# A change to a kernel

A Trainium2 kernel in raw Bass. Each change is traced through the code before it is run; then its result is given, and at the end why.

## The inputs

From the reference program:

~~~python
D_MODEL = 1024
BATCH = 1
SEQ = 1024
DEPTH = 1
SSD_HEADS = 8
SSD_HEAD_DIM = 64
SSD_INNER = SSD_HEADS * SSD_HEAD_DIM
SSD_GROUPS = 2
SSD_STATE = 128
SSD_CONV = 4
SSD_CHUNK = 128
SSD_XBC = SSD_INNER + 2 * SSD_GROUPS * SSD_STATE
DT_MIN = 0.001
DT_MAX = 0.1
MLA_HEADS = 8
MLA_NOPE = 64
MLA_ROPE = 32
MLA_QK = MLA_NOPE + MLA_ROPE
MLA_V = 64
MLA_Q_RANK = 256
MLA_KV_RANK = 128
MLA_INNER = MLA_HEADS * MLA_V
ROPE_THETA = 10000.0
ATTN_BLOCK = 128
MAX_POS_OFFSET = 4096
D_MIX = SSD_INNER + MLA_INNER
IN_SPLITS = (SSD_INNER, SSD_XBC, SSD_HEADS, MLA_Q_RANK, MLA_KV_RANK, MLA_ROPE)
D_IN_PROJ = sum(IN_SPLITS)
MOE_GROUPS = 4
MOE_EXPERTS_PER_GROUP = 8
MOE_EXPERTS = MOE_GROUPS * MOE_EXPERTS_PER_GROUP
MOE_TOP_K = 2
MOE_FF = 256
N_MOD = 6
EPS = 1e-6
kernel_name = "hymba_ssd_mla_hmoe_block"
~~~

The reference program's inputs, by name, type and shape:

~~~text
x: float32 [1, 1024, 1024]
c: float32 [1, 1024]
positions: int32 [1, 1024]
ada_w: float32 [1, 1024, 6144]
ada_b: float32 [1, 6144]
pre_norm_mix: float32 [1, 1024]
post_norm_mix: float32 [1, 1024]
pre_norm_ffn: float32 [1, 1024]
post_norm_ffn: float32 [1, 1024]
w_in: float32 [1, 1024, 1960]
conv_w: float32 [1, 4, 1024]
conv_b: float32 [1, 1024]
dt_bias: float32 [1, 8]
a_log: float32 [1, 8]
d_skip: float32 [1, 8]
ssd_norm: float32 [1, 512]
q_norm: float32 [1, 256]
w_uq: float32 [1, 256, 8, 96]
kv_norm: float32 [1, 128]
w_ukv: float32 [1, 128, 8, 128]
mla_out_norm: float32 [1, 512]
w_out: float32 [1, 1024, 1024]
w_group_router: float32 [1, 1024, 4]
b_group_router: float32 [1, 4]
w_expert_router: float32 [1, 1024, 32]
b_expert_router: float32 [1, 4, 8]
w_gate: float32 [1, 32, 1024, 256]
w_up: float32 [1, 32, 1024, 256]
w_down: float32 [1, 32, 256, 1024]
~~~

## The kernel

This version passes the check below. Parts that the changes do not touch are left out, as marked.

~~~python
import math
from contextlib import ExitStack
import numpy as np
import concourse.bass as bass
from concourse import mybir
F32 = mybir.dt.float32
BF16 = mybir.dt.bfloat16
I32 = mybir.dt.int32
ALU = mybir.AluOpType
ACT = mybir.ActivationFunctionType
AX_X = mybir.AxisListType.X
P = 128
# ... lines 13 to 18 left out
def hybrid_block(nc, x, c, positions, ada_w, ada_b, pre_norm_mix, post_norm_mix, pre_norm_ffn,
# ... lines 20 to 22 left out
    _, T, D = x.shape
    NT = T // P
    KC = D // P
# ... lines 26 to 28 left out
    IN_SSD = ssd_norm.shape[1]
# ... lines 30 to 32 left out
    RQ, MH, QK = w_uq.shape[1:]
# ... lines 34 to 39 left out
    QC = RQ // P
    REST = H + RQ + RKV + ROPE
    NG, EPG = b_expert_router.shape[1:]
    E = NG * EPG
    FF = w_gate.shape[3]
    FC = FF // P
    PAD = TAPS - 1
    HALF = 512
# ... lines 48 to 50 left out
    with ctx:
# ... lines 52 to 54 left out
        def keep(name, shape, dt=F32):
# ... lines 56 to 59 left out
        ident = keep("ident", [P, P])
# ... lines 61 to 66 left out
        SPENT = at[0]
# ... lines 68 to 70 left out
        G2 = keep("G2", [P, D])
# ... lines 72 to 76 left out
        FRONT = at[0]
# ... lines 78 to 96 left out
        stat = keep("stat", [P, 8, NT])
        rstd = keep("rstd", [P, 8, NT])
# ... lines 99 to 105 left out
        HT = P // 2
        RING = 6
        NTILE = (E + 2 * T // HT) // 2
        assert 2 * NTILE <= P
        idx_i = keep("idx_i", [P, NTILE], I32)
        dst_i = keep("dst_i", [P, NTILE], I32)
        v_tab = keep("v_tab", [P, 2, NT])
        wts = keep("wts", [P, 2, NT])
        free_i = keep("free_i", [P, E], I32)
        pair_i = keep("pair_i", [P, 2], I32)
        tok_id = keep("tok_id", [P, NT])
        REGION = at[0]
        def place(name, off, shape, dt=F32):
            return nc.alloc_sbuf_tensor_at(name, shape, dt, offset=REGION + off)
        W_IN_B = KC * w_in.shape[2] * 4
        R_A = 0
        R_HT = W_IN_B
        R_X = R_HT + KC * T * 4
        R_Z = R_X + (NCT * (T + PAD) * 4 + 31) // 32 * 32
        R_U = R_Z + NT * IN_SSD * 4
        LAT = REST - H
        R_S = R_U + NT * LAT * 4
        R_END = R_S + 24576
# ... lines 129 to 145 left out
        junk = place("junk", R_END, [P, D])
# ... lines 147 to 189 left out
        y_rows = nc.dram_tensor("y_rows", [2 * T, D], F32).ap()
        x2_rows = nc.dram_tensor("x2_rows", [T, D], F32).ap()
# ... lines 192 to 201 left out
        LANE = HT
        front = lambda name, off, shape: nc.alloc_sbuf_tensor_at(name, shape, F32, offset=FRONT + off)
        logits = front("logits", 0, [P, NT, NG + E])
        both = front("both", 1152, [P, NT, E])
        before = front("before", 2176, [P, NT, E])
        lm, cand = (front(f"lm{i}", 3200 + 128 * i, [P, E]) for i in range(2))
        g_max = front("top0", 3584, [P, NT])
        code = front("code", 3680, [P, 1])
        g_code, g_mask = (front(f"g_code{i}", 3712 + 32 * i, [P, NG]) for i in range(2))
        rev = front("rev", 3776, [P, E])
        rank, high, lane = (front(f"rank{i}", 3904 + 64 * i, [P, 2, NT]) for i in range(3))
        g_ex = front("g_ex", 4096, [P, NT, NG])
# ... lines 214 to 219 stand in the diff
        lane_v = place("lane_v", R_A + 24576, [P, 2, NT - 1, LANE])
        lane_last = place("lane_last", R_A + 86016, [P, 2, LANE])
        h2_diag = place("h2_diag", R_A + 86016 + 2 * LANE * 4, [P, P])
        picked = place("picked", R_S + 20480, [P, 2, NT, E])
        prod = place("prod", R_S + 22528, [P, 2, NT, E])
        half_oh = place("half_oh", R_S + 12288, [P, 2, NT, 2 * NTILE])
# ... lines 226 to 232 stand in the diff
        assert 4 * T <= 2 ** 23 and T & (T - 1) == 0
        HID_BANK = (4, 7)
        assert FF == FC * P and FC == len(HID_BANK)
        W_OFF = [R_A + 32768, R_A + 57344, R_A + 112640, R_A + 88064, R_A, R_A + 137216]
        assert len(W_OFF) == RING and all(o % 32 == 0 for o in W_OFF) and E * 4 == 128
        UNIT = 8
        SLOT = (2 * KC + 4 * FC) * FF // UNIT
        ring = place("ring", R_A, [P, (R_END + 4096) // (4 * UNIT), UNIT])
# ... lines 241 to 268 stand in the diff
            first_copied first_turned first_small ada_row_loaded rows_loaded c_ready ada_step acc_ready mod1_ready mod_rows_ready
            mod_summed sq_done rstd_done xn_done xT_done hT_act hT_dve unit_done unit_act unit_dve z_done z_read
            rest_done rest_read conv_done conv_silu consts_T consts_read angle_done trig_done c_sq_done
            w_up_loaded kpe_step kpe_spread cn_done cT_done cT_read rope_step kn_done kn_act kn_dve qn_done qn_act qn_dve
# ... lines 273 to 275 left out
            ssd_xds ssd_prevd ssd_y ssd_offr fold_pool fold_pe fold_dve w_out_loaded ssd_ysum y_sq_done cat_done catT_done catT_act catT_dve yo_done
            yo_sq y_out x_res_loaded0 x_res_loaded1 x2_done x2_sq h2_half h2_done h2_stored0 h2_stored1 h2T_done
# ... lines 278 to 285 stand in the diff
            first_loaded0 first_loaded1 first_loaded3 first_loaded4 first_loaded5 first_loaded6 first_loaded7 first_copied first_turned
            c_ready ada_step acc_ready mod1_ready mod_rows_ready mod_summed sq_done xn_done xT_done hT_act
# ... lines 288 to 311 left out
        QUAD = NT // 2
# ... lines 313 to 327 left out
        def _(sp):
# ... lines 329 to 368 left out
            for k in range(QC):
                sp.dma_start(uq_nope[:, k, :, :], uq_v[:, k, :, 0:NOPE]).then_inc(S["w_up_loaded"], 16)
                sp.dma_start(uq_pe[:, k, :, :], uq_v[:, k, :, NOPE:]).then_inc(S["w_up_loaded"], 16)
            sp.dma_start(uk_nope[:, :, :], w_ukv[0][:, :, 0:NOPE]).then_inc(S["w_up_loaded"], 16)
            sp.dma_start(uv_w[:, :, :], w_ukv[0][:, :, NOPE:]).then_inc(S["w_up_loaded"], 16)
# ... lines 374 to 377 left out
            for i, t_ in enumerate((G1, B2, A2, G2)):
                sp.dma_start(t_[:, :], rows(mod_out[i // 2, i % 2 * D:(i % 2 + 1) * D])).then_inc(S["ada_row_loaded"], 16)
            sp.wait_ge(S["cn_done"], NT)
# ... lines 381 to 386 stand in the diff
            pool_steps[0] += 1
            if more is None:
                pool.tensor_scalar(rstd[:, q:q + n, t], stat[:, q:q + n, t], EPS, None, ALU.add).then_inc(S["pool_step"], 1)
            else:
                pool.tensor_scalar(rstd[:, q:q + n, t], stat[:, q:q + n, t], more, EPS, ALU.add, ALU.add).then_inc(S["pool_step"], 1)
            pool.wait_ge(S["pool_step"], pool_steps[0])
            pool.tensor_tensor(rstd[:, q:q + n, t], rstd[:, q:q + n, t], minus_half[:, 0:n], ALU.pow)\
                .then_inc(S[done], 1)
        @block.gpsimd
        def _(pool):
            def link(ins):
                pool_steps[0] += 1
                ins.then_inc(S["pool_step"], 1)
# ... lines 400 to 417 left out
            pool.affine_select(out=causal_b[:, :], in_=causal_b[:, :], pattern=[[-1, P]], compare_op=ALU.is_ge,
                               fill=NEG, base=0, channel_multiplier=1).then_inc(S["masks_made"], 1)
# ... lines 420 to 431 left out
            pool.tensor_copy(k_rep[:, :, :, :], k_pe[:, :, :].unsqueeze(2).to_broadcast([P, NT, P // ROPE, ROPE]))\
                .then_inc(S["kpe_spread"], 1)
            pool.wait_ge(S["cn_done"], NT)
            for h in range(1, MH, 2):
# ... lines 436 to 441 stand in the diff
                pool.tensor_copy(kT[h][pe_rows(h), :], kT[h % 2][pe_rows(h), :]).then_inc(S["kpe_copied"], 1)
            f = lambda t: t[:, :, :]
            pool.wait_ge(S["kpe_copied"], MH - 2)
            link(pool.tensor_tensor(f(dt_x), dt_raw[:, :, :], dtb[:, :].unsqueeze(1).to_broadcast([P, NT, H]), ALU.add))
# ... lines 446 to 460 left out
            link(pool.tensor_tensor(f(dt_all), f(dt_r), f(dt_m), ALU.add))
# ... lines 462 to 467 stand in the diff
                link(pool.tensor_tensor(fold[:, :, :], v[:, :].rearrange("p (j k) -> p k j", k=KC), ident[:, :].unsqueeze(1).to_broadcast([P, KC, P]), ALU.mult))
# ... lines 469 to 481 left out
        def _(act):
# ... lines 483 to 486 left out
            def mean_square(t):
# ... lines 488 to 490 left out
                act.activation(junk[:, :], x_in[t][:, :], ACT.Square, scale=D ** -0.5,
                               accum_out=stat[:, 0, t:t + 1]).then_inc(S["sq_done"], 1)
# ... lines 493 to 538 left out
            def latent_T(t):
                act.wait_ge(S["cT_done"], t + 1)
                cols, b = slice(t * P, (t + 1) * P), latent_bank(t)
                for k in range(QC):
                    act.activation(cT[:, k, cols], BANK[b][:, k * P:(k + 1) * P], ACT.Copy, scale=qn_col[:, k:k + 1])
                act.activation(cT[:, QC, cols], BANK[b][:, QC * P:RKC * P], ACT.Copy,
                               scale=kvn_col[:, :]).then_inc(S["cT_read"], 1)
            for t in range(NT):
# ... lines 547 to 555 left out
                act.activation(junk[:, 0:RQ], u2[:, t, 0:RQ], ACT.Square, scale=RQ ** -0.5,
                               accum_out=stat[:, 1, t:t + 1]).then_inc(S["c_sq_done"], 1)
                act.activation(junk[:, RQ:RQ + RKV], u2[:, t, RQ:RQ + RKV], ACT.Square, scale=RKV ** -0.5,
                               accum_out=stat[:, 2, t:t + 1]).then_inc(S["c_sq_done"], 1)
# ... lines 560 to 1103 left out
        ROUND = float(2 ** 23)
        FAR = 1.5 * ROUND
        STEPS = 23
        def gather(pool, n):
            pool.indirect_dma_start(x_g[n % 2][:, :], None, h2_rows,
                                    bass.IndirectOffsetOnAxis(ap=idx_i[:, n:n + 1], axis=0),
                                    bounds_check=T - 1, oob_is_err=False).then_inc(S[f"xg_loaded{n % 2}"], 16)
# ... lines 1111 to 1126 left out
        def out_parts(t):
            lo, hi = sorted(out_banks(t))
# ... lines 1129 to 1131 left out
        with nc.Block() as block:
            @block.sync
            def _(sp):
# ... lines 1135 to 1184 left out
                def landed(e):
                    for part in "wud":
                        sp.wait_ge(S[f"{part}_loaded{e % RING}"], 16 * (e // RING + 1))
                        sp.sem_inc(S[f"{part}_ready"], 1)
                def last_step(e):
                    return sp.value_load(free_i[0:1, e:e + 1], min_val=1, max_val=NTILE)
                for e in range(RING - 2):
# ... lines 1192 to 1200 stand in the diff
                    used = last_step(e - RING)
                    sp.wait_ge(S["gate_done"], used)
                    sp.wait_ge(S["near_gu_act"], used)
                    load_gate(sp, e, r)
                    sp.wait_ge(S["gu_done"], used)
                    sp.wait_ge(S["near_gu_dve"], used)
                    load_up(sp, e, r)
                    sp.wait_ge(S["dn_done"], used)
# ... lines 1209 to 1236 stand in the diff
                    pool.sem_clear(S[name])
                pool.wait_ge(S["cums_exp"], 1)
# ... lines 1239 to 1256 left out
                for t in range(-3, NT):
# ... lines 1258 to 1266 left out
                    if tile(t):
                        inverse_root(pool, 6, t, S["x2_sq"], t + 1, 1, "rstd_x2")
                    if 0 < t + 3 < NT - 1:
                        carried(t + 3)
                for u in range(2):
# ... lines 1272 to 1301 stand in the diff
                pe.wait_ge(S["adt_done"], 1)
# ... lines 1303 to 1306 left out
                pe.matmul(BANK[5][:, 0:NG + E], ones[:, :], fold_r[:, 0, :], start=True, stop=True).then_inc(S["fold_pe"], 1)
                def busy(bank, n):
                    for _ in range(n):
                        pe.matmul(BANK[bank][:, 0:P], ident[:, :], ones[:, :], start=True, stop=True)
# ... lines 1311 to 1544 left out
                def down(n, w):
# ... lines 1546 to 1553 left out
                    for j in range(D // HALF):
                        for k in range(FC):
                            if j == 0 and k:
                                pe.wait_ge(S["th_read"], FC * n + k + 1)
# ... lines 1558 to 1561 left out
                    last.then_inc(S["dn_done"], 1)
                def run(lo, hi):
                    tokens_T(lo, True)
                    tokens_T(lo, False)
                    if lo == 0:
                        pe.wait_ge(S["pairs_made"], 1)
                    nxt = pair(lo)
                    for n in range(lo, hi):
# ... lines 1570 to 1574 left out
                        hidden_T(n)
                        if n + 1 < hi:
# ... lines 1577 to 1593 stand in the diff
                act.activation(dec_in[:, :, :], acs[:, :, :], ACT.Exp)
                act.activation(dec_all[:, :, :], tot[:, :, :], ACT.Exp)
                act.activation(dec_out[:, :, :], dec_out[:, :, :], ACT.Exp).then_inc(S["cums_exp"], 1)
                def b_of(ch):
# ... lines 1598 to 1600 left out
                    act.activation(b_tok[ch % 2][:, :], BANK[1][:, 0:G * P], ACT.Copy).then_inc(S["ssd_b"], 1)
# ... lines 1602 to 1605 left out
                def y_squares(t):
# ... lines 1607 to 1610 left out
                    act.activation(junk[:, 0:INNER], y_mla[:, t, :], ACT.Square, scale=INNER ** -0.5,
                                   accum_out=stat[:, 4, t:t + 1]).then_inc(S["y_sq_done"], 1)
                    act.wait_ge(S["ssd_y"], t + 1)
                    act.wait_ge(S["y_sq_done"], 2 * t + 1)
                    act.activation(junk[:, 0:IN_SSD], zs[:, t, :], ACT.Square, scale=IN_SSD ** -0.5,
                                   accum_out=stat[:, 3, t:t + 1]).then_inc(S["y_sq_done"], 1)
# ... lines 1617 to 1623 left out
                def out_square(t):
# ... lines 1625 to 1628 left out
                    for cols, banked in out_parts(t):
                        last = act.activation(junk[:, cols], banked, ACT.Square, scale=D ** -0.5,
                                              accum_out=stat[:, 1 if cols.start else 5, t:t + 1])
                    last.then_inc(S["yo_sq"], 1)
                def x2_square(t):
# ... lines 1634 to 1636 left out
                    act.activation(junk[:, :], x2[t % 2][:, :], ACT.Square, scale=D ** -0.5,
                                   accum_out=stat[:, 6, t:t + 1]).then_inc(S["x2_sq"], 1)
# ... lines 1639 to 1676 left out
                for j in range(2):
# ... lines 1678 to 1681 left out
                    if j == 0:
                        act.wait_ge(S["h2_sum"], 1)
                        act.wait_ge(S["h2_stored1"], 16 * (NT // 2 - 1))
                        act.activation(h2[1][:, :], PS[:, 6:8, :].rearrange("p a n -> p (a n)"), ACT.Copy).then_inc(S["h2_done"], 1)
                act.wait_ge(S["route_act"], 1)
                act.activation(g_ex[:, :, :], g_ex[:, :, :], ACT.Exp).then_inc(S["router_exp"], 1)
                act.wait_ge(S["route_act"], 2)
                act.activation(e2[:, :], e2[:, :], ACT.Exp).then_inc(S["router_exp"], 1)
# ... lines 1690 to 1711 stand in the diff
                def nearer(n, w, need):
                    act.wait_ge(S["w_ready"], need)
# ... lines 1714 to 1716 left out
                    act.activation(near_gu[:, 0, 0:half], w[:, 0:half], ACT.Copy).then_inc(S["near_half"], 1)
                    act.activation(near_gu[:, 0, half:], w[:, half:2 * half], ACT.Copy).then_inc(S["near_gu_act"], 1)
                    act.wait_ge(S["u_ready"], need)
                    act.sem_inc(S["u_here"], 1)
                def nearer_down(n, w, need):
                    act.wait_ge(S["d_ready"], need)
                    act.sem_inc(S["d_here"], 1)
                    if n:
                        act.wait_ge(S["dn_done"], n)
                    act.activation(near_dn[0][:, :], w[:, 2 * KC * FF + 0 * D:2 * KC * FF + 1 * D], ACT.Copy).then_inc(S["near_dn_act"], 1)
                def run(lo, hi):
                    if lo == 0:
                        act.wait_ge(S["pairs_made"], 1)
                    src = source(lo)
                    nearer(lo, *src)
                    nearer_down(lo, *src)
                    tx(lo)
                    for n in range(lo, hi):
# ... lines 1735 to 1763 stand in the diff
                    step_dve[0] += 1
                    ins.then_inc(S["dve_step"], 1)
# ... lines 1766 to 1776 left out
                dve.tensor_tensor(rb_row[:, :], BANK[5][:, 0:NG + E], rb_row[:, :], ALU.add).then_inc(S["fold_dve"], 1)
# ... lines 1778 to 1818 left out
                def state_of(ch):
                    dve.wait_ge(S["ssd_state"], ch + 1)
                    if ch:
                        dve.wait_ge(S["ssd_prevd"], ch)
                        dve.wait_ge(S["ssd_off"], ch)
                        ins = dve.tensor_tensor(state[:, :], BANK[0], state_d[:, :], ALU.add)
                    else:
                        ins = dve.tensor_copy(state[:, :], BANK[0])
                    ins.then_inc(S["ssd_prev"], 1)
                def y_diag(ch):
                    y = y_part[ch % 2][:, :]
                    dve.wait_ge(S["ssd_diag"], ch + 1)
                    if ch:
                        dve.wait_ge(S["ssd_offr"], ch)
                        ins = dve.tensor_tensor(y, BANK[3], y, ALU.add)
                    else:
                        ins = dve.tensor_copy(y, BANK[3])
# ... lines 1836 to 1880 left out
                def choose(t):
# ... lines 1882 to 1892 left out
                    for j in range(2):
                        ins = dve.tensor_scalar(picked[:, j, t, :], iota_row[:, 0:E], cand[:, j:j + 1], None, ALU.is_equal)
# ... lines 1895 to 2003 left out
                r, hi, lo = (v[:, :, NT - 1] for v in (rank, high, lane))
# ... lines 2005 to 2027 left out
                for u in range(2):
                    ins = dve.tensor_scalar(put_f[u * LANE:(u + 1) * LANE, :], BANK[6][0:LANE, u:2 * NTILE:2], ROUND - 1.0, None, ALU.add)
                link(ins)
                dve.tensor_scalar(idx_i[:, :], put_i[:, :], 1, 2 * T - 1, ALU.logical_shift_right, ALU.bitwise_and).then_inc(S["idx_read"], 1)
                dve.tensor_scalar(dst_i[:, :], put_i[:, :], 4 * T - 1, None, ALU.bitwise_and).then_inc(S["dst_read"], 1)
                dve.tensor_tensor(g_ex[:, :, :], logits[:, :, 0:NG], wide(g_max, NG), ALU.subtract).then_inc(S["route_act"], 1)
                dve.tensor_tensor(e2[:, :], top8[:, :, 1], top8[:, :, 0], ALU.subtract).then_inc(S["route_act"], 1)
                dve.tensor_scalar(free_i[:, :], incl, 1.0, None, ALU.add).then_inc(S["pair_step"], 1)
                for i, o in enumerate(W_OFF):
                    ins = dve.memset(off_row[:, i::RING], float(o // (4 * UNIT)))
# ... lines 2038 to 2045 left out
                dve.wait_ge(S["pair_step"], 1)
                dve.wait_ge(S["x2_stored1"], 16 * NT // 2)
                dve.wait_ge(S["h2_done"], NT)
                dve.tensor_scalar(free_i[:, :], free_i[:, :], 1, None, ALU.logical_shift_right).then_inc(S["pairs_made"], 1)
                dve.wait_ge(S["router_exp"], 2)
# ... lines 2051 to 2067 stand in the diff
                        dve.tensor_tensor(hid[b][:, k, :], BANK[3][:, k:FF:FC], hid_s[b][:, k::FC], ALU.mult)\
# ... lines 2069 to 2076 stand in the diff
                def y_of(n):
                    b = n % 2
# ... lines 2079 to 2085 stand in the diff
                        dve.wait_ge(S["gu_done"], n)
                    dve.tensor_copy(near_gu[:, 1, :], w[:, 1 * KC * FF:2 * KC * FF]).then_inc(S["near_gu_dve"], 1)
                def nearer_down(n, w):
                    dve.wait_ge(S["d_here"], n + 1)
                    if n:
                        dve.wait_ge(S["dn_done"], n)
                    dve.tensor_copy(near_dn[1][:, :], w[:, 2 * KC * FF + 1 * D:2 * KC * FF + 2 * D]).then_inc(S["near_dn_dve"], 1)
                def run(lo, hi):
                    if lo == 0:
                        dve.wait_ge(S["pairs_made"], 1)
                    src = slot_of(dve, 2 * lo + 1)
# ... lines 2097 to 2105 stand in the diff
                            tx(n + 1)
                            nearer(n + 1, src)
# ... lines 2108 to 2136 stand in the diff
        "w_expert_router", "b_expert_router", "w_gate", "w_up", "w_down"]
def kernel(**inputs):
# ... lines 2139 to 2148 left out
    shape = inputs["x"].shape
# ... lines 2150 to 2153 left out
~~~

## The check

Each version is built for the chip and then run in the instruction-level simulator with its race detector on. The run must end, and the outputs must be finite and agree with the reference within bounds. A version can fail by a data race, a semaphore race, a deadlock, NaN or inf, wrong values, a read of memory that it has not written, or a refusal by the build. The simulator fills memory that was never written with NaN and refuses most reads of bytes that still belong to an earlier tile.

## Change 1, to the kernel above

~~~diff
--- before.py
+++ after.py
@@ -214,6 +214,17 @@
         g_sum, e2, den = (front(f"den{i}", 4224 + 32 * i, [P, NT]) for i in range(3))
         top8 = front("top8", 4320, [P, NT, 8])
         at8 = nc.alloc_sbuf_tensor_at("at8", [P, 8], mybir.dt.uint32, offset=FRONT + 4576)
+        ext = front("ext", 4096, [P, NT, 2, 4])
+        ext_i = ext.bitcast(I32)
+        second = front("second", 4352, [P, 2, NT])
+        spot = front("spot", 4416, [P, 2, NT])
+        SLOTS = 6
+        WEIGHT, FIRST_AT, OTHER_AT, OUT_ROW = range(4)
+        tab = front("tab", 4480, [P, SLOTS, 4])
+        tab_i = tab.bitcast(I32)
+        half_j = front("half_j", 4576, [P, 2, NT])
+        ext_rows = nc.dram_tensor("ext_rows", [2 * T + 1, 4], F32).ap()
+        zeros = place("zeros", R_U + 4096, [P, D])
         R_RT = R_A + 161792
         R_XG = R_RT + 16384
         lane_oh = place("lane_oh", R_S + 16384, [P, 2, NT, LANE])
@@ -226,7 +237,7 @@
         late = lambda name, i, shape: place(name, R_S + 4096 + 128 * i, shape)
         n_half, base_t, near32, incl, upto, off_row, off_hit = (late(f"late{i}", i, [P, E])[:, :] for i in range(7))
         he_f, off_f = (late(f"he{i}", 7 + i, [P, 1])[:, :] for i in range(2))
-        base_j, half_j = (late(f"base_j{i}", 9 + i, [P, 2, NT]) for i in range(2))
+        base_j = late("base_j", 9, [P, 2, NT])
         put_f = place("put_f", R_S + 4096 + 128 * 11, [P, NTILE])
         put_i = put_f.bitcast(I32)
         SLOT_PARTS = ((0, 0, NT), (1, 0, NT // 2), (1, NT // 2, NT))
@@ -241,28 +252,20 @@
         slots = [ring[:, o // (4 * UNIT):o // (4 * UNIT) + SLOT, :].rearrange("p a b -> p (a b)") for o in W_OFF]
         w_gu = [v[:, 0:2 * KC * FF].rearrange("p (s k f) -> p s k f", s=2, k=KC) for v in slots]
         w_dn = [v[:, 2 * KC * FF:].rearrange("p (k n) -> p k n", k=FC) for v in slots]
-        x_g = [place(f"x_g{i}", R_XG + 4096 * i, [P, D]) for i in range(2)]
-        xg_T = [nc.alloc_sbuf_tensor_at(f"xg_T{i}", [P, KC, P], F32, offset=SPENT + 4096 * i) for i in range(2)]
+        spent = lambda name, off, shape: nc.alloc_sbuf_tensor_at(name, shape, F32, offset=SPENT + off)
+        x_g = 2 * [place("x_g", R_XG, [P, D])]
+        xg_T = 2 * [spent("xg_T", 0, [P, KC, P])]
+        y_o = [spent("y_o0", 4096, [P, D]), place("y_o1", R_A + 83968, [P, D])]
+        x_o = place("x_o", R_XG + 4096, [P, D])
+        x_end = [spent("x_end0", 0, [P, D]), place("x_end1", R_XG, [P, D])]
         y_e = [place(f"y_e{i}", R_A + 24576 + 4096 * i, [P, D]) for i in range(2)]
         near_gu = place("near_gu", R_RT, [P, 2, KC * FF])
         near_dn = [nc.alloc_sbuf_tensor_at(f"near_dn{i}", [P, D], F32, offset=o) for i, o in enumerate((SPENT + 8192, FRONT))]
-        hid_s = [place(f"hid_s{i}", R_A + 81920 + 1024 * i, [P, FF]) for i in range(2)]
-        hid = [place(f"hid{i}", R_A + 83968 + 1024 * i, [P, FC, P]) for i in range(2)]
-        hid_T = [place(f"hid_T{i}", R_A + 86016 + 1024 * i, [P, FC, P]) for i in range(2)]
-        YG_OFF = [R_A + 8192 * i for i in range(NT)]
-        YS_OFF = [R_A + 65536 + 4096 * i for i in range(4)] + [R_S + 4096 * i for i in range(4)]
-        y_g = [place(f"y_g{i}", o, [P, 2, D]) for i, o in enumerate(YG_OFF)]
-        y_sum = [place(f"y_sum{i}", o, [P, D]) for i, o in enumerate(YS_OFF)]
-        PE_TILES = (1, 2, 3, 5, 6, 7)
-        x2_all = place("x2_all", R_A + 88064, [P, NT, D])
-        w_diag = place("w_diag", R_A + 120832, [P, 2 * len(PE_TILES), P])
+        hid_s = 2 * [spent("hid_s", -2048, [P, FF])]
+        hid = 2 * [spent("hid", -1024, [P, FC, P])]
+        hid_T = 2 * [place("hid_T", R_A + 81920, [P, FC, P])]
         PS = ctx.enter_context(nc.psum_tensor("PS", [P, 8, HALF], F32))
         BANK = [PS[:, i, :] for i in range(8)]
-        def on_pe(t):
-            return sum(1 for v in PE_TILES if v < t)
-        def pe_sum(t):
-            n = PE_TILES.index(t) % 4 * 2
-            return PS[:, n:n + 2, :].rearrange("p a n -> p (a n)")
         NAMES = """c_loaded small_loaded masks_made x_loaded0 x_loaded1 x_loaded2 x_loaded3 x_loaded4 x_loaded5 x_loaded6 x_loaded7
             win_x_loaded0 win_x_loaded1 win_x_loaded2 win_x_loaded3 win_rest_loaded ada_loaded0 ada_loaded1 hs_dve win_hi_loaded
             first_loaded0 first_loaded1 first_loaded2 first_loaded3 first_loaded4 first_loaded5 first_loaded6 first_loaded7
@@ -278,8 +281,8 @@
             h2T_act h2T_dve lg_done lg_read w_r_loaded rt_both w_loaded0 w_loaded1 w_loaded2 w_loaded3 w_loaded4 w_loaded5 pool_step dve_step""".split()
         S = {n: sem(n) for n in NAMES}
         LATE = """tx_done tx_act tx_dve gu_done silu_done hid_done th_done th_read dn_done ye_act ye_dve ye_stored0
-            ye_stored1 w_ready tx_half x2_stored0 x2_stored1 x2_back near_half near_gu_act near_gu_dve near_dn_act near_dn_dve pair_step pairs_made xg_loaded0 xg_loaded1 ya_scaled ysum_done ysum_sq o_scaled o_done o_stored yg_loaded0 yg_loaded1 yg_loaded2
-            yg_loaded3 yg_loaded4 yg_loaded5 yg_loaded6 yg_loaded7 moe_stored w_diag ysum_pe
+            ye_stored1 w_ready tx_half x2_stored0 x2_stored1 near_half near_gu_act near_gu_dve near_dn_act near_dn_dve pair_step pairs_made xg_loaded0 xg_loaded1 tab_here0 tab_here1 other_here0 other_here1 x_here0 x_here1 out_stored0 out_stored1
+            fin_sum fin_sq fin_root fin_step fin_done ext_step ext_made ext_stored
             rstd_y rstd_yo rstd_x2 rank_early rev_made gate_done u_loaded0 u_loaded1 u_loaded2 u_loaded3 u_loaded4 u_loaded5
             d_loaded0 d_loaded1 d_loaded2 d_loaded3 d_loaded4 d_loaded5 u_ready d_ready u_here d_here router_exp route_act ranks_done slots_done idx_done idx_read dst_read lanes_made lanes_scaled x2T_half counts_done h2_scaled h2_sum acs_out lgT_done lgT_read rows_here0 rows_here1""".split()
         EARLY = """x_loaded0 x_loaded1 win_x_loaded0 win_rest_loaded ada_loaded0 ada_loaded1 first_loaded2 ada_row_loaded
@@ -381,6 +384,9 @@
             sp.wait_ge(S["kpe_step"], 6)
             sp.dma_start(w_r[:, :, 0:NG], w_group_router[0].rearrange("(p k) n -> p k n", k=KC)).then_inc(S["w_r_loaded"], 16)
             sp.dma_start(w_r[:, :, NG:], w_expert_router[0].rearrange("(p k) n -> p k n", k=KC)).then_inc(S["w_r_loaded"], 16)
+            sp.wait_ge(S["masks_made"], 2)
+            sp.dma_start(y_rows.rearrange("(p a) d -> p a d", p=P), zeros[:, :].unsqueeze(1).to_broadcast([P, 2 * NT, D]))\
+                .then_inc(S["w_up_loaded"], 16)
         pool_steps = [0]
         def inverse_root(pool, q, t, ready, value, n=1, done="rstd_done", more=None):
             pool.wait_ge(ready, value)
@@ -436,6 +442,8 @@
                 pool.memset(qT[h][0:ROPE, :], 0.0)
                 last = pool.memset(kT[h][0:ROPE, :], 0.0)
             last.then_inc(S["pad_zeroed"], 1)
+            pool.memset(zeros[:, :], 0.0).then_inc(S["masks_made"], 1)
+            pool.wait_ge(S["masks_made"], 2)
             pool.wait_ge(S["kpe_act"], NH2)
             pool.wait_ge(S["kpe_dve"], NH2)
             for h in range(2, MH):
@@ -462,6 +470,7 @@
             pool.wait_ge(S["a_exp"], 1)
             link(pool.tensor_tensor(f(adt), f(dt_all), a_row[:, :].unsqueeze(1).to_broadcast([P, NT, H]), ALU.mult))
             pool.tensor_scalar(f(adt), f(adt), -1.0, None, ALU.mult).then_inc(S["adt_done"], 1)
+            pool.wait_ge(S["w_up_loaded"], 16 * (2 * QC + 3))
             pool.wait_ge(S["w_r_loaded"], 32)
             pool.wait_ge(S["ada_row_loaded"], 16 * 4 * (PARTS - 1))
             for i, v in enumerate((B2, A2)):
@@ -1192,9 +1201,12 @@
                     landed(e)
                 sp.wait_ge(S["h2_stored1"], 16 * NT // 2)
                 sp.wait_ge(S["xg_loaded0"], 16)
-                sp.wait_ge(S["xg_loaded1"], 16)
                 load_up(sp, 5, 5)
                 sp.wait_ge(S["pairs_made"], 1)
+                sp.wait_ge(S["ext_made"], 2)
+                sp.dma_start(ext_rows[0:2 * T, :].rearrange("(t p j) k -> p t (j k)", p=P, j=2), ext[:, :, :, :].rearrange("p t j k -> p t (j k)"))\
+                    .then_inc(S["ext_stored"], 16)
+                sp.dma_start(ext_rows[2 * T:, :], tab[0:1, SLOTS - 1, :]).then_inc(S["ext_stored"], 16)
                 for e in range(RING, E):
                     r = e % RING
                     landed(e - 2)
@@ -1209,28 +1221,6 @@
                     load_down(sp, e, r)
                 landed(E - 2)
                 landed(E - 1)
-                used = last_step(E - RING + 2)
-                sp.wait_ge(S["dn_done"], used)
-                for t in range(NT):
-                    sp.dma_start(x2_all[:, t, :], x2_rows[t * P:(t + 1) * P, :]).then_inc(S["x2_back"], 16)
-                def all_scattered(n_done):
-                    for b in range(2):
-                        sp.wait_ge(S[f"ye_stored{b}"], 16 * len(range(b, n_done, 2)))
-                more = sp.snap(last_step(E - 1))
-                with sp.If(more > STEPS):
-                    all_scattered(NTILE)
-                all_scattered(STEPS)
-                for t in range(NT):
-                    sp.dma_start(y_g[t][:, :, :], y_rows[2 * t * P:2 * (t + 1) * P, :].rearrange("(p j) d -> p j d", j=2))\
-                        .then_inc(S[f"yg_loaded{t}"], 16)
-                for t in range(NT - 1):
-                    sp.wait_ge(S["o_done"], t + 1)
-                    sp.dma_start(out[0, t * P:(t + 1) * P, :], y_sum[t][:, :]).then_inc(S["o_stored"], 16)
-                for h in range(D // HALF):
-                    sp.wait_ge(S["o_done"], NT + h)
-                    cols = slice(h * HALF, (h + 1) * HALF)
-                    sp.dma_start(out[0, (NT - 1) * P:, cols], y_sum[NT - 1][:, cols]).then_inc(S["o_stored"], 16)
-                sp.wait_ge(S["o_stored"], 16 * (NT + 1))
             @block.gpsimd
             def _(pool):
                 for name in LATE:
@@ -1272,30 +1262,81 @@
                     pool.wait_ge(S[f"h2_stored{u}"], 16 * NT // 2)
                 pool.wait_ge(S["idx_read"], 1)
                 gather(pool, 0)
-                gather(pool, 1)
+                def counted(name, n):
+                    pool.wait_ge(S[f"{name}{n % 2}"], 16 * (n // 2))
+                def indexed(n, c):
+                    return bass.IndirectOffsetOnAxis(ap=tab_i[:, n % SLOTS, c:c + 1], axis=0)
+                def entries(n):
+                    counted("tab_here", n)
+                    pool.indirect_dma_start(tab[:, n % SLOTS, :], None, ext_rows,
+                                            bass.IndirectOffsetOnAxis(ap=dst_i[:, n:n + 1], axis=0),
+                                            bounds_check=2 * T, oob_is_err=False).then_inc(S[f"tab_here{n % 2}"], 16)
                 def scatter(n):
                     b = n % 2
-                    if n == 0:
-                        pool.wait_ge(S["dst_read"], 1)
+                    counted("tab_here", n + 2)
+                    counted("ye_stored", n)
                     pool.wait_ge(S["ye_act"], n + 1)
                     pool.wait_ge(S["ye_dve"], n + 1)
-                    pool.indirect_dma_start(y_rows, bass.IndirectOffsetOnAxis(ap=dst_i[:, n:n + 1], axis=0),
-                                            y_e[b][:, :], None,
+                    pool.indirect_dma_start(y_rows, indexed(n, FIRST_AT), y_e[b][:, :], None,
                                             bounds_check=2 * T - 1, oob_is_err=False).then_inc(S[f"ye_stored{b}"], 16)
+                def other_rows(n):
+                    counted("ye_stored", n + 1)
+                    counted("ye_stored", n + 2)
+                    counted("other_here", n)
+                    if n >= 2:
+                        pool.wait_ge(S["fin_done"], n - 1)
+                    pool.indirect_dma_start(y_o[n % 2][:, :], None, y_rows, indexed(n, OTHER_AT),
+                                            bounds_check=2 * T - 1, oob_is_err=False).then_inc(S[f"other_here{n % 2}"], 16)
+                def root(n):
+                    inverse_root(pool, 7, n % NT, S["fin_sq"], n + 1, 1, "fin_root")
+                def residual_rows(n, x_of):
+                    counted("x_here", n)
+                    pool.indirect_dma_start(x_of[:, :], None, x2_rows, indexed(n, OUT_ROW),
+                                            bounds_check=T - 1, oob_is_err=False).then_inc(S[f"x_here{n % 2}"], 16)
+                def all_out(n):
+                    counted("out_stored", n + 1)
+                    counted("out_stored", n)
+                def out_rows(n, x_of):
+                    counted("out_stored", n)
+                    pool.wait_ge(S["fin_done"], n + 1)
+                    pool.indirect_dma_start(out[0], indexed(n, OUT_ROW), x_of[:, :], None,
+                                            bounds_check=T - 1, oob_is_err=False).then_inc(S[f"out_stored{n % 2}"], 16)
                 def run(lo, hi):
-                    for n in range(lo, hi):
-                        if n >= 2:
-                            pool.wait_ge(S["tx_done"], n - 1)
-                            gather(pool, n)
-                        if n >= lo + 3:
-                            scatter(n - 3)
-                    for n in range(hi - 3, hi):
-                        scatter(n)
-                    for b in range(2):
-                        pool.wait_ge(S[f"ye_stored{b}"], 16 * len(range(b, hi, 2)))
+                    if lo:
+                        pool.wait_ge(S["tx_done"], lo)
+                        gather(pool, lo)
+                    pool.wait_ge(S["tx_done"], lo + 1)
+                    gather(pool, lo + 1)
+                    pool.wait_ge(S["ext_stored"], 32)
+                    entries(lo)
+                    entries(lo + 1)
+                    for m in range(lo, hi):
+                        if m - 1 >= lo:
+                            scatter(m - 1)
+                        if m - 3 >= lo:
+                            out_rows(m - 3, x_o)
+                        if m - 1 >= lo:
+                            other_rows(m - 1)
+                        if m - 2 >= lo:
+                            root(m - 2)
+                            all_out(m - 2)
+                            residual_rows(m - 2, x_o)
+                        if m + 2 < hi:
+                            pool.wait_ge(S["tx_done"], m + 2)
+                            gather(pool, m + 2)
+                            entries(m + 2)
+                    pool.wait_ge(S["gu_done"], hi)
+                    residual_rows(hi - 2, x_end[0])
+                    residual_rows(hi - 1, x_end[1])
+                    scatter(hi - 1)
+                    other_rows(hi - 1)
+                    out_rows(hi - 3, x_o)
+                    root(hi - 2)
+                    out_rows(hi - 2, x_end[0])
+                    root(hi - 1)
+                    out_rows(hi - 1, x_end[1])
+                    all_out(hi)
                 steps(pool, run)
-                for t in range(NT):
-                    inverse_root(pool, 7, t, S["ysum_sq"], t + 1)
             @block.tensor
             def _(pe):
                 adt_f = adt[:, :, :].rearrange("p t h -> p (t h)")
@@ -1577,17 +1618,6 @@
                             tokens_T(n + 1, False)
                         down(n, now)
                 steps(pe, run)
-                pe.wait_ge(S["w_diag"], 1)
-                busy(7, 44)
-                for n, t in enumerate(PE_TILES):
-                    pe.wait_ge(S[f"yg_loaded{t}"], 16)
-                    if n >= 4:
-                        pe.wait_ge(S["o_scaled"], PE_TILES[n - 4] + 1)
-                    for j in range(D // HALF):
-                        for k in range(2):
-                            last = pe.matmul(BANK[n % 4 * 2 + j], w_diag[:, 2 * n + k, :], y_g[t][:, k, j * HALF:(j + 1) * HALF],
-                                             start=(k == 0), stop=(k == 1))
-                    last.then_inc(S["ysum_pe"], 1)
             @block.scalar
             def _(act):
                 act.wait_ge(S["cums_read"], 3)
@@ -1690,22 +1720,32 @@
                 def tx(n):
                     b = n % 2
                     act.wait_ge(S["tx_half"], n + 1)
-                    if n >= 2:
-                        act.wait_ge(S["gu_done"], n - 1)
+                    if n:
+                        act.wait_ge(S["gu_done"], n)
                     act.activation(xg_T[b][:, 0:KC // 2, :], BANK[0].rearrange("p (k n) -> p k n", n=P), ACT.Copy)\
                         .then_inc(S["tx_act"], 1)
                 def silu(n):
                     b = n % 2
                     act.wait_ge(S["gate_done"], n + 1)
-                    if n >= 2:
-                        act.wait_ge(S["hid_done"], FC * (n - 1))
+                    if n:
+                        act.wait_ge(S["hid_done"], FC * n)
                     act.activation(hid_s[b][:, :], BANK[2][:, 0:FF], ACT.Silu).then_inc(S["silu_done"], 1)
                 def y_of(n):
                     b = n % 2
                     act.wait_ge(S["dn_done"], n + 1)
                     if n >= 2:
                         act.wait_ge(S[f"ye_stored{b}"], 16 * (n // 2))
-                    act.activation(y_e[b][:, 0:HALF], BANK[5], ACT.Copy).then_inc(S["ye_act"], 1)
+                        act.wait_ge(S["fin_sq"], n - 1)
+                    act.wait_ge(S[f"tab_here{b}"], 16 * (n // 2 + 1))
+                    act.activation(y_e[b][:, 0:HALF], BANK[5], ACT.Copy, scale=tab[:, n % SLOTS, WEIGHT:WEIGHT + 1]).then_inc(S["ye_act"], 1)
+                def square(n):
+                    b = n % 2
+                    act.wait_ge(S["fin_sum"], n + 1)
+                    act.wait_ge(S[f"ye_stored{b}"], 16 * (n // 2 + 1))
+                    if n >= NT:
+                        act.wait_ge(S["fin_root"], n - NT + 1)
+                    act.activation(y_e[b][:, :], y_o[b][:, :], ACT.Square, scale=D ** -0.5,
+                                   accum_out=stat[:, 7, n % NT:n % NT + 1]).then_inc(S["fin_sq"], 1)
                 def source(n):
                     w = slot_of(act, 2 * n + 1)
                     return w, act.value_load(pair_i[2 * n + 1:2 * n + 2, 1:2], min_val=1, max_val=E)
@@ -1735,29 +1775,17 @@
                         if n + 1 < hi:
                             src = source(n + 1)
                         silu(n)
+                        if n - 2 >= lo:
+                            square(n - 2)
                         if n + 1 < hi:
                             tx(n + 1)
                             nearer(n + 1, *src)
                         y_of(n)
                         if n + 1 < hi:
                             nearer_down(n + 1, *src)
+                    square(hi - 2)
+                    square(hi - 1)
                 steps(act, run)
-                def scaled(t):
-                    act.wait_ge(S[f"yg_loaded{t}"], 16)
-                    act.activation(y_sum[t][:, :], y_g[t][:, 0, :], ACT.Copy, scale=wts[:, 0, t:t + 1])\
-                        .then_inc(S["ya_scaled"], 1)
-                scaled(0)
-                for t in range(NT):
-                    if t + 1 < NT and t + 1 not in PE_TILES:
-                        scaled(t + 1)
-                    if t in PE_TILES:
-                        act.wait_ge(S["ysum_pe"], PE_TILES.index(t) + 1)
-                    else:
-                        act.wait_ge(S["ysum_done"], t + 1 - on_pe(t))
-                    if t:
-                        act.wait_ge(S["ysum_sq"], t)
-                    act.activation(junk[:, :], pe_sum(t) if t in PE_TILES else y_sum[t][:, :], ACT.Square, scale=D ** -0.5,
-                                   accum_out=stat[:, 7, t:t + 1]).then_inc(S["ysum_sq"], 1)
             @block.vector
             def _(dve):
                 def link(ins):
@@ -2051,17 +2079,17 @@
                 link(dve.tensor_reduce(g_sum[:, :], g_ex[:, :, :], AX_X, ALU.add))
                 link(dve.scalar_tensor_tensor(den[:, :], e2[:, :], 1.0, g_sum[:, :], ALU.add, ALU.mult))
                 link(dve.reciprocal(wts[:, 0, :], den[:, :]))
-                dve.tensor_tensor(wts[:, 1, :], wts[:, 0, :], e2[:, :], ALU.mult)
+                dve.tensor_tensor(wts[:, 1, :], wts[:, 0, :], e2[:, :], ALU.mult).then_inc(S["ext_step"], 1)
                 def tx(n):
                     b = n % 2
                     dve.wait_ge(S["tx_done"], n + 1)
-                    if n >= 2:
-                        dve.wait_ge(S["gu_done"], n - 1)
+                    if n:
+                        dve.wait_ge(S["gu_done"], n)
                     dve.tensor_copy(xg_T[b][:, KC // 2:, :], BANK[1].rearrange("p (k n) -> p k n", n=P)).then_inc(S["tx_dve"], 1)
                 def gated(n):
                     b = n % 2
-                    if n >= 2:
-                        dve.wait_ge(S["th_done"], FC * (n - 1))
+                    if n:
+                        dve.wait_ge(S["th_done"], FC * n)
                     dve.wait_ge(S["silu_done"], n + 1)
                     dve.wait_ge(S["gu_done"], n + 1)
                     for k in range(FC):
@@ -2069,8 +2097,8 @@
                             .then_inc(S["hid_done"], 1)
                 def th(n):
                     b = n % 2
-                    if n >= 2:
-                        dve.wait_ge(S["dn_done"], n - 1)
+                    if n:
+                        dve.wait_ge(S["dn_done"], n)
                     for k in range(FC):
                         dve.wait_ge(S["th_done"], FC * n + k + 1)
                         dve.tensor_copy(hid_T[b][:, k, :], BANK[HID_BANK[k]][:, 0:P]).then_inc(S["th_read"], 1)
@@ -2079,7 +2107,40 @@
                     dve.wait_ge(S["dn_done"], n + 1)
                     if n >= 2:
                         dve.wait_ge(S[f"ye_stored{b}"], 16 * (n // 2))
-                    dve.tensor_copy(y_e[b][:, HALF:], BANK[6]).then_inc(S["ye_dve"], 1)
+                        dve.wait_ge(S["fin_sq"], n - 1)
+                    dve.wait_ge(S[f"tab_here{b}"], 16 * (n // 2 + 1))
+                    dve.tensor_scalar(y_e[b][:, HALF:], BANK[6], tab[:, n % SLOTS, WEIGHT:WEIGHT + 1], None, ALU.mult).then_inc(S["ye_dve"], 1)
+                def entry(c):
+                    return ext_i[:, :, :, c].rearrange("p t j -> p j t")
+                def table():
+                    for j in range(2):
+                        ins = dve.tensor_tensor(second[:, j, :], half_j[:, j, :], half_j[:, 1 - j, :], ALU.is_gt)
+                    ins.then_inc(S["ext_step"], 1)
+                    dve.wait_ge(S["ext_step"], 1)
+                    dve.tensor_copy(ext[:, :, :, WEIGHT].rearrange("p t j -> p j t"), wts[:, :, :])
+                    dve.tensor_scalar(tab_i[:, SLOTS - 1, :], tok_id[:, 0:4], 0.0, 8.0 * T, ALU.mult, ALU.add)
+                    dve.tensor_scalar(dst_i[:, :], dst_i[:, :], 2 * T, None, ALU.min).then_inc(S["ext_made"], 1)
+                    dve.wait_ge(S["ext_step"], 2)
+                    dve.scalar_tensor_tensor(spot[:, :, :], second[:, :, :], 4.0 * T, v_tab[:, :, :], ALU.mult, ALU.add).then_inc(S["ext_step"], 1)
+                    for j in range(2):
+                        dve.scalar_tensor_tensor(entry(OUT_ROW)[:, j, :], second[:, 1 - j, :], 4.0 * T, tok_id[:, :], ALU.mult, ALU.add)
+                    dve.wait_ge(S["ext_step"], 3)
+                    dve.tensor_scalar(entry(FIRST_AT), spot[:, :, :], -1.0, None, ALU.add)
+                    for j in range(2):
+                        ins = dve.tensor_scalar(entry(OTHER_AT)[:, j, :], spot[:, 1 - j, :], -1.0, None, ALU.add)
+                    ins.then_inc(S["ext_made"], 1)
+                def summed(n):
+                    b = n % 2
+                    dve.wait_ge(S[f"other_here{b}"], 16 * (n // 2 + 1))
+                    dve.wait_ge(S["ye_act"], n + 1)
+                    dve.tensor_tensor(y_o[b][:, :], y_o[b][:, :], y_e[b][:, :], ALU.add).then_inc(S["fin_sum"], 1)
+                def finished(n, x_of):
+                    y = y_o[n % 2][:, :]
+                    dve.wait_ge(S["fin_root"], n + 1)
+                    dve.scalar_tensor_tensor(y, y, rstd[:, 7, n % NT:n % NT + 1], G2[:, :], ALU.mult, ALU.mult).then_inc(S["fin_step"], 1)
+                    dve.wait_ge(S[f"x_here{n % 2}"], 16 * (n // 2 + 1))
+                    dve.wait_ge(S["fin_step"], n + 1)
+                    dve.tensor_tensor(x_of[:, :], y, x_of[:, :], ALU.add).then_inc(S["fin_done"], 1)
                 def nearer(n, w):
                     dve.wait_ge(S["u_here"], n + 1)
                     if n:
@@ -2097,9 +2158,15 @@
                     nearer(lo, src)
                     nearer_down(lo, src)
                     tx(lo)
+                    if lo == 0:
+                        table()
                     for n in range(lo, hi):
                         if n + 1 < hi:
                             src = slot_of(dve, 2 * n + 3)
+                        if n - 3 >= lo:
+                            finished(n - 3, x_o)
+                        if n - 2 >= lo:
+                            summed(n - 2)
                         gated(n)
                         th(n)
                         if n + 1 < hi:
@@ -2108,29 +2175,12 @@
                         y_of(n)
                         if n + 1 < hi:
                             nearer_down(n + 1, src)
+                    finished(hi - 3, x_o)
+                    summed(hi - 2)
+                    finished(hi - 2, x_end[0])
+                    summed(hi - 1)
+                    finished(hi - 1, x_end[1])
                 steps(dve, run)
-                for n, t in enumerate(PE_TILES):
-                    last = dve.tensor_tensor(w_diag[:, 2 * n:2 * n + 2, :], ident[:, :].unsqueeze(1).to_broadcast([P, 2, P]),
-                                             wts[:, :, t:t + 1].to_broadcast([P, 2, P]), ALU.mult)
-                last.then_inc(S["w_diag"], 1)
-                def summed(t):
-                    dve.wait_ge(S["ya_scaled"], t + 1 - on_pe(t))
-                    dve.scalar_tensor_tensor(y_sum[t][:, :], y_g[t][:, 1, :], wts[:, 1, t:t + 1],
-                                             y_sum[t][:, :], ALU.mult, ALU.add).then_inc(S["ysum_done"], 1)
-                summed(0)
-                for t in range(NT):
-                    if t + 1 < NT and t + 1 not in PE_TILES:
-                        summed(t + 1)
-                    y = y_sum[t][:, :]
-                    dve.wait_ge(S["rstd_done"], 2 * NT + t + 1)
-                    dve.scalar_tensor_tensor(y, pe_sum(t) if t in PE_TILES else y, rstd[:, 7, t:t + 1], G2[:, :], ALU.mult, ALU.mult)\
-                        .then_inc(S["o_scaled"], 1)
-                    dve.wait_ge(S["o_scaled"], t + 1)
-                    if t == 0:
-                        dve.wait_ge(S["x2_back"], 16 * NT)
-                    for h in range(1 if t < NT - 1 else D // HALF):
-                        cols = slice(0, D) if t < NT - 1 else slice(h * HALF, (h + 1) * HALF)
-                        dve.tensor_tensor(y[:, cols], y[:, cols], x2_all[:, t, cols], ALU.add).then_inc(S["o_done"], 1)
 _INS = ["x", "c", "positions", "ada_w", "ada_b", "pre_norm_mix", "post_norm_mix", "pre_norm_ffn",
         "post_norm_ffn", "w_in", "conv_w", "conv_b", "dt_bias", "a_log", "d_skip", "ssd_norm", "q_norm",
         "w_uq", "kv_norm", "w_ukv", "mla_out_norm", "w_out", "w_group_router", "b_group_router",
~~~

### Trace

1. The diff, in order.
- FRONT gets `ext`, `second`, `spot`, `tab` and a moved `half_j`; DRAM gets `ext_rows`; `zeros` sits at R_U+4096.
- `x_g`, `xg_T`, `hid_s`, `hid`, `hid_T` become single buffers; `y_o`, `x_o`, `x_end` are new; the final y_g/y_sum/w_diag buffers go.
- LATE loses 18 names and gains 16.
- SP zeroes `y_rows` on `w_up_loaded`, stores `ext_rows`, and loses the tail.
- Pool gains the zero memset, entries, other_rows, root, residual_rows and out_rows.
- PE loses the tail. ACT gains a weighted `y_of` and `square`. DVE gains `table`, `summed` and `finished`.

2. FRONT bytes, NT=8. `ext` is 8·2·4·4=256, 4096..4352, over `g_ex`, `g_sum/e2/den` and the head of `top8` (4320..4576). `second` is 4352..4416, `spot` 4416..4480, `tab` 4480..4576, all over `top8`. `half_j` is 4576..4640, over `at8`. Is `top8` still read? Its printed reader is the `e2` subtract, which increments `route_act`; ACT waits for 2, and DVE waits `router_exp` 2 before `table`. `e2` is last read by the `wts[:, 1]` multiply, which raises `ext_step` to 1, and `table` waits 1 before writing `ext`. `near_dn[1]` covers only FRONT..+4096. The last 32 bytes of `half_j` pass the end of `at8`; their former owner is on left-out lines.

3. The region. W_IN_B=8·1960·4=62720, R_X=95488, R_Z=128352, R_U=144736, R_S=158048, R_END=182624. Ring slots cover 0..24576, 32768..81920 and 88064..161792. `y_e` is 24576..32768, `hid_T` 81920..82944, `y_o1` 83968..88064: none meets a slot. `x_o` is 182272..186368, over the end of `prod` and `junk`, both no longer used in the run. `half_j` leaves R_S because `near_gu` (161792..178176) covers its old place, and `table` runs after `nearer`. `hid_s` and `hid` lie 2048 bytes below SPENT, over names on left-out lines.

4. Does `zeros` race? It occupies 148832..152928, inside u2. Pool writes it after `cn_done` NT; the later readers of u2 are left out. SP waits `masks_made` 2, and Pool itself waits for the memset. The DMA is the seventh on `w_up_loaded` (2·2+2 before), and Pool waits 16·(2·2+3)=112 before the fold, so no scatter precedes it. Can the extra 16 meet an older wait for 96? That wait and the order against it are left out; no printed line shows a clash.

5. `table` values. The mantissa is `v_tab`−1, giving row 2t+j. An empty lane has 2^23−1, bits 0x4AFFFFFE; and-ing with 4095 gives 4094, and the min with 2T makes 2048, the extra row holding 8192 in all fields. As fp32 that weight is a subnormal; its three indices are out of bounds. For the later half, `second`=1: FIRST_AT gains 4096 and is skipped, OTHER_AT is the partner's row, OUT_ROW the token. For the earlier half FIRST_AT is valid, while OTHER_AT and OUT_ROW are skipped. Each token is therefore output once. `(t p j)` gives row 256t+2p+j, matching 2·token+j. `ext_made` reaches 2 after `dst_i` and the last OTHER_AT write, then SP stores and Pool waits 32.

6. Can both experts share one tile? Then the partner row comes from scatter(n) itself. `other_rows(n)` calls `counted(n+1)` and `counted(n+2)`; for n=4 these wait stored1 ≥32 (tiles 1, 3) and stored0 ≥48 (0, 2, 4). All scatters through n have landed, as the full DMA semaphore count promises.

7. Single `x_g`: gather(1) waits `tx_done` 1, gather(m+2) waits m+2, so the tile before is transposed. SP's dropped `xg_loaded1` wait would have preceded the release of gather(1)'s successor work; gather(1) now waits on `tx_done`, and the old second buffer is not in slot 5. For `xg_T`, tx(n) waits `gu_done` n. `hid_s` waits `hid_done` 2n, `hid` waits `th_done` 2n, `hid_T` waits `dn_done` n. Each is the previous trip's last reader.

8. Loop by hand, m=5 on Pool: scatter(4), out_rows(2), other_rows(4), root(3), all_out(3), residual(3), gather(7), entries(7). out_rows(2) needs `fin_done` 3, from DVE finished(2) at n=5. That needs root(2) and residual(2), from Pool step 4. other_rows(4) needs `fin_done` 3. root(3) needs square(3) in ACT trip 5, fed by summed(3) in DVE trip 5, fed by other_rows(3) in Pool step 4. ACT trip 5 needs gate(5), whose gather(5) was step 3. No cycle.
First trips: m=0 has only gather(2) and entries(2). entries(0) needs `ext_stored`, which needs `table`, after tx(0) on DVE and gather(0), already issued.

9. Last trips, hi=23: step 22 does root(20), residual(20). The tail waits `gu_done` 23, loads both `x_end`, scatters 22, then other_rows(22) needs `fin_done` 21, finished(20) after the DVE loop. root(21) follows summed(21), whose other_rows(21) was step 22. `all_out(23)` waits stored0 ≥192 and stored1 ≥176, all 23 tiles. A second run to 32 starts from those counts, and `x_g` (also `x_end1`) is then free.

10. Reuse of `tab`: entries(m+2) hits slot m−4. all_out(m−2) has waited for outputs through m−3, so tile m−4 is finished. `x_o` gets the same cover. `y_o` reuse waits `fin_done` n−1. `square` scribbles on `y_e` after `fin_sum` and `ye_stored`; both y_of(n) wait `fin_sq` n−1. `stat` row 7 reuse waits `fin_root`. `summed` gets DVE's own half through `other_here`, behind `ye_dve`.

11. Does the gather of `y_rows` in flight meet scatter(n+1)? Rows differ: each first row is written once, and the reads name rows landed earlier. Old scatters n and n+1 were unordered on distinct rows too. Skipped lanes of `y_o`, `x_o`, `x_end[0]` and `x_g` keep older data from `A2` or reused regions (hT, junk, xg_T), and their results have no valid output row.

12. Legality: pointer scalars are [P,1] fp32; BANK[6] is one PSUM input in `y_of`; Pool touches no PSUM. Fewer LATE names than before.

13. No fault follows from the printed lines. The riskiest access is the index table `tab`, closed by `all_out(m - 2)`. Residual doubt sits with the bytes below SPENT, `zeros` over u2 and the extra `w_up_loaded` increment, whose neighbours are left out. The forecast is a pass.

Verdict before the run: it passes the check (chance of passing: 68 in 100).

### Result

The version passed the check. It also gave the right result on a Trainium2 chip.

## Why change 1 passed

A near version failed with a data race:

~~~text
RaceCondition: Single-core race (core 0)
READ(wts_93) without proper synchronization with prior op WRITE(wts_93) which is DVE instruction #722, but this READ is only synchronized with DVE instructions through #721.
Prior Instruction I-16054 : DVE TensorTensor wait:S[dve_step]>=165 out=[dt.float32@wts_93_set+8:[[16, 128], [1, 8]]] in=[dt.float32@wts_93_set:[[16, 128], [1, 8]], dt.float32@den1_240_set:[[8, 128], [1, 8]]] op=AluOpType.mult 
Current Instruction I-16097 : DVE TensorCopy out=[dt.float32@ext_244_set:[[64, 128], [4, 2], [8, 8]]] in=[dt.float32@wts_93_set:[[16, 128], [1, 16]]] 
~~~

From that version to this one:

~~~diff
--- before.py
+++ after.py
@@ -2080,5 +2080,5 @@
                 link(dve.scalar_tensor_tensor(den[:, :], e2[:, :], 1.0, g_sum[:, :], ALU.add, ALU.mult))
                 link(dve.reciprocal(wts[:, 0, :], den[:, :]))
-                dve.tensor_tensor(wts[:, 1, :], wts[:, 0, :], e2[:, :], ALU.mult)
+                dve.tensor_tensor(wts[:, 1, :], wts[:, 0, :], e2[:, :], ALU.mult).then_inc(S["ext_step"], 1)
                 def tx(n):
                     b = n % 2
@@ -2117,12 +2117,13 @@
                         ins = dve.tensor_tensor(second[:, j, :], half_j[:, j, :], half_j[:, 1 - j, :], ALU.is_gt)
                     ins.then_inc(S["ext_step"], 1)
+                    dve.wait_ge(S["ext_step"], 1)
                     dve.tensor_copy(ext[:, :, :, WEIGHT].rearrange("p t j -> p j t"), wts[:, :, :])
                     dve.tensor_scalar(tab_i[:, SLOTS - 1, :], tok_id[:, 0:4], 0.0, 8.0 * T, ALU.mult, ALU.add)
                     dve.tensor_scalar(dst_i[:, :], dst_i[:, :], 2 * T, None, ALU.min).then_inc(S["ext_made"], 1)
-                    dve.wait_ge(S["ext_step"], 1)
+                    dve.wait_ge(S["ext_step"], 2)
                     dve.scalar_tensor_tensor(spot[:, :, :], second[:, :, :], 4.0 * T, v_tab[:, :, :], ALU.mult, ALU.add).then_inc(S["ext_step"], 1)
                     for j in range(2):
                         dve.scalar_tensor_tensor(entry(OUT_ROW)[:, j, :], second[:, 1 - j, :], 4.0 * T, tok_id[:, :], ALU.mult, ALU.add)
-                    dve.wait_ge(S["ext_step"], 2)
+                    dve.wait_ge(S["ext_step"], 3)
                     dve.tensor_scalar(entry(FIRST_AT), spot[:, :, :], -1.0, None, ALU.add)
                     for j in range(2):
~~~

The break that the near version shows is in `table()`, which reads `wts` back on the engine that wrote it. The copy into `ext[:, :, :, WEIGHT]` takes all 16 weights per partition, and the last 8 come from the multiply into `wts[:, 1, :]`.

In this version that multiply carries `.then_inc(S["ext_step"], 1)`, and `dve.wait_ge(S["ext_step"], 1)` stands before the copy. The later of the two `second` compares raises the count to 2 and `spot` to 3, each with its own wait.

The near version had neither the increment nor the early wait. Its message names the pair: WRITE(wts_93) by I-16054, the multiply, and READ by I-16097, the TensorCopy, ordered only through #721 where #722 was needed. The reciprocal's half passes because `link` covers it.

The deciding rule comes from the message: queue order on DVE does not order a read after a write. The Trainium skill's Vector page agrees that the DRAIN does not make this safe, but measured that one intervening DVE op removes the stale read. Here the `second` compares, among others, intervene, so harm on a chip from the near version is not shown (not run).

The trace in hindsight. The forecast was right. Step 2 came nearest: it quoted the multiply that "raises `ext_step` to 1" and the wait, but only for reuse of `e2`'s bytes. It missed that the copy reads `wts`, so the near version's race went unnamed; step 13 chose `tab`.

Step 11's list "(hT, junk, xg_T)" is false for `x_g`, which meets none of the three: `x_g` is 178176..182272, over the end of `lane_oh`, `picked` (178528..180576) and the start of `prod`. Its conclusion stands, since those lanes have no valid output row.

Steps 2, 3 and 4 rested on left-out lines for `half_j`'s last 32 bytes, the bytes below SPENT, `zeros` over `u2` and the extra `w_up_loaded` increment; step 5 also presumed `v_tab`'s contents. The pass settles these doubts for the checker.

To carry over. When a change adds a DVE read of a tile that DVE wrote earlier, find an increment on that write or on a later DVE compute instruction and a wait for it before the read (or an explicit drain between the two), and recount every later wait on the same semaphore. A wait kept for buffer reuse may also be the one that orders the data.
